# A change to a kernel

A Trainium2 kernel in Tile. Each change is traced through the code before it is run; then its result is given, and at the end why.

## The inputs

From the reference program:

~~~python
D_MODEL = 1024
BATCH = 1
SEQ = 512
DEPTH = 1
D_MIX = D_MODEL
D_CONV = D_MIX // 2
D_ATTN = D_MIX - D_CONV
CONV_WIDTH = 3
CONV_GROUPS = 8
HEAD_DIM = 64
V_DIM = 2 * HEAD_DIM
N_HEADS = D_ATTN // V_DIM
Q_WIDTH = N_HEADS * 2 * HEAD_DIM
D_IN = 3 * D_CONV + 2 * Q_WIDTH + N_HEADS * V_DIM
Q_BLOCK = 128
N_EXPERT_GROUPS = 4
EXPERTS_PER_GROUP = 8
TOP_K = 2
D_EXPERT = D_MODEL // 2
EPS = 1e-6
kernel_name = "hymba_conv_diffattn_hmoe_layer"
_drawn_inputs = setup_inputs
def setup_inputs(seed: int = 0) -> dict:
    key = jax.random.key(seed)
    ks = jax.random.split(key, 20)
    f32 = jnp.float32
    G, E, F = N_EXPERT_GROUPS, EXPERTS_PER_GROUP, D_EXPERT
    def nrm(k, shape, scale):
        return jax.random.normal(k, shape, f32) * scale
    return {
        "x": nrm(ks[0], (BATCH, SEQ, D_MODEL), 1.0),
        "attn_norm_g": 1.0 + nrm(ks[1], (DEPTH, D_MODEL), 0.02),
        "w_in": nrm(ks[2], (DEPTH, D_MODEL, D_IN), D_MODEL ** -0.5),
        "conv_w": nrm(ks[3], (DEPTH, CONV_WIDTH, D_CONV), CONV_WIDTH ** -0.5),
        "conv_out_g": 1.0 + nrm(ks[4], (DEPTH, D_CONV), 0.02),
        "q_norm_g": 1.0 + nrm(ks[5], (DEPTH, HEAD_DIM), 0.02),
        "k_norm_g": 1.0 + nrm(ks[6], (DEPTH, HEAD_DIM), 0.02),
        "lambda_q1": nrm(ks[7], (DEPTH, HEAD_DIM), 0.1),
        "lambda_k1": nrm(ks[8], (DEPTH, HEAD_DIM), 0.1),
        "lambda_q2": nrm(ks[9], (DEPTH, HEAD_DIM), 0.1),
        "lambda_k2": nrm(ks[10], (DEPTH, HEAD_DIM), 0.1),
        "attn_subln_g": 1.0 + nrm(ks[11], (DEPTH, V_DIM), 0.02),
        "w_out": nrm(ks[12], (DEPTH, D_MIX, D_MODEL), D_MIX ** -0.5),
        "ffn_norm_g": 1.0 + nrm(ks[13], (DEPTH, D_MODEL), 0.02),
        "w_router_group": nrm(ks[14], (DEPTH, D_MODEL, G), D_MODEL ** -0.5),
        "w_router_expert": nrm(ks[15], (DEPTH, D_MODEL, G * E), D_MODEL ** -0.5),
        "w_exp_gate": nrm(ks[16], (DEPTH, G, E, D_MODEL, F), D_MODEL ** -0.5),
        "w_exp_up": nrm(ks[17], (DEPTH, G, E, D_MODEL, F), D_MODEL ** -0.5),
        "w_exp_down": nrm(ks[18], (DEPTH, G, E, F, D_MODEL), F ** -0.5),
    }
def setup_inputs(seed=0):
    import zlib
    import numpy as np
    out = dict(_drawn_inputs(seed))
    spreads = {}
    factors = {'conv_out_g': 9.578,
     'q_norm_g': 2.965,
     'k_norm_g': 3.057,
     'lambda_q2': 4.067,
     'lambda_k2': 6.71,
     'attn_subln_g': 11.789,
     'lambda_q1': 8.0,
     'lambda_k1': 8.0,
     'ffn_norm_g': 5.679}
    for name, (base, spread) in spreads.items():
        noise = np.random.default_rng([zlib.crc32(name.encode()), seed]).standard_normal(out[name].shape)
        drawn = base * np.exp(spread * noise) if base else spread * noise
        out[name] = __import__('jax').numpy.asarray(drawn.astype(out[name].dtype))
    for name, factor in factors.items():
        out[name] = (out[name] * factor).astype(out[name].dtype)
    return out
~~~

## The kernel

This version passes the check below. Parts that the changes do not touch are left out, as marked.

~~~python
import math
from contextlib import ExitStack
import concourse.bass as bass
import concourse.tile as tile
from concourse import mybir
from concourse._compat import with_exitstack
F32 = mybir.dt.float32
F32R = mybir.dt.float32r
F16 = mybir.dt.float16
BF = mybir.dt.bfloat16
I32 = mybir.dt.int32
AF = mybir.ActivationFunctionType
OP = mybir.AluOpType
AX = mybir.AxisListType
P = 128
D = 1024
S = 512
NT = S // P
KD = D // P
NG = 4
NEG = 8
NE = NG * NEG
FE = 512
SLOTS = 64
NH = 4
HD = 64
EPS = 1e-6
# ... lines 28 to 34 stand in the diff
          ffn_norm_g, w_router_group, w_router_expert, w_exp_gate, w_exp_up, w_exp_down, out):
    nc = tc.nc
    V, A, T = nc.vector, nc.scalar, nc.tensor
    cons = ctx.enter_context(tc.tile_pool(name="cons", bufs=1))
    ring = ctx.enter_context(tc.tile_pool(name="ring", bufs=RING))
    ps_cm = tc.tile_pool(name="ps1", bufs=1, space=bass.MemoryType.PSUM)
    psum = ps_cm.__enter__()
    BANKS = {"A": 2, "K": 2, "S": 2, "T": 1, "O": 1}
    ctx.enter_context(tc.manual_schedule())
    def bank(tag, name, shape=(P, 512)):
        return psum.tile(list(shape), F32, name=name, tag=tag, bufs=BANKS[tag])
    def rtile(name, shape, dt=F32):
        return ring.tile(list(shape), dt, name=name, tag="w")
    def bc(ap, n):
        return ap.to_broadcast(n)
    c1_cm = tc.tile_pool(name="c1", bufs=1, reuse_waits="tile")
    c1 = c1_cm.__enter__()
    ws_cm = tc.tile_pool(name="ws", bufs=2, side="right", reuse_waits="tile")
    ws = ws_cm.__enter__()
    pt_cm = tc.tile_pool(name="pt", bufs=1, reuse_waits="tile")
    pt = pt_cm.__enter__()
    pq_cm = tc.tile_pool(name="pq", bufs=1, reuse_waits="tile")
    pq = pq_cm.__enter__()
    tiles = []
# ... lines 59 to 72 left out
    def load_w(n):
        while n_loaded[0] <= min(n, len(tiles) - 1):
# ... lines 75 to 77 left out
            raws[i] = ws.tile([P, nk, ncol], F32, name="raw", tag="raw", bufs=3)
            nc.sync.dma_start(raws[i], w[0].rearrange("(k p) f -> p k f", p=P)[:, k0:k0 + nk, c0:c0 + ncol])
    def split_w(i):
        if i < N_END:
            _, k0, nk, c0, ncol = tiles[i]
            his[i] = ws.tile([P, nk, ncol], F32R, name="whi", tag="whi")
            los[i] = ws.tile([P, nk, ncol], F32R, name="wlo", tag="wlo")
            A.activation(his[i], raws[i], AF.Copy)
            if i < 4:
                split_lo(i)
            else:
                add(chain(True), 0 if i < 12 else 2, split_lo, i, key=("lo", i))
    def split_lo(i):
        V.tensor_sub(los[i], raws.pop(i), his[i].bitcast(F32))
        load_w(i + 3)
    def split(hi, lo, raw):
        A.activation(hi, raw, AF.Copy)
        V.tensor_sub(lo, raw, hi.bitcast(F32))
    def mm3(o, lh, ll, rh, rl, start, stop):
        T.matmul(o, lh, rh, start=start, stop=False)
        T.matmul(o, lh, rl, start=False, stop=False)
        T.matmul(o, ll, rh, start=False, stop=stop)
    A.preload_act_table_set("natural_log_exp_and_others")
    y = cons.tile([P, NT, D], F32, name="y")
    xr = x[0].rearrange("(c p) d -> p c d", p=P)
    ga = pq.tile([8, P], F32, name="ga")
    nc.sync.dma_start(ga, attn_norm_g.rearrange("o (k p) -> (o k) p", p=P))
    for i in range(4):
        nc.sync.dma_start(y[:, :, 256 * i:256 * i + 256], xr[:, :, 256 * i:256 * i + 256])
        if i < 3:
            load_w(i)
    jp = pq.tile([P, P], I32, name="jp")
    nc.gpsimd.iota(jp, pattern=[[1, P]], base=0, channel_multiplier=-1)
    gst = pq.tile([27, P], F32, name="gst")
    G = nc.gpsimd
    G.dma_start(gst[0:4], conv_out_g.rearrange("o (k p) -> (o k) p", p=P))
    G.dma_start(gst[4:16], conv_w.rearrange("o w (k p) -> (o w k) p", p=P))
    G.dma_start(gst[16:17], attn_subln_g)
    for r, g in ((17, q_norm_g), (18, k_norm_g)):
# ... lines 117 to 124 stand in the diff
    wr = ring.tile([P, KD, NG + NE], F32, name="wr", tag="w")
    qk_raw = {b: rtile(f"qk{b}", [P, NT, 512]) for b in range(2)}
    G.dma_start(wr[:, :, 0:NG], w_router_group[0].rearrange("(k p) g -> p k g", p=P))
    G.dma_start(wr[:, :, NG:], w_router_expert[0].rearrange("(k p) g -> p k g", p=P))
# ... lines 129 to 134 stand in the diff
    G.iota(prio32, pattern=[[-1, NE]], base=NE, channel_multiplier=0, allow_small_or_imprecise_dtypes=True)
    eidx = cons.tile([P, NE], F32, name="eidx")
    G.iota(eidx, pattern=[[1, NE]], base=0, channel_multiplier=0,
           allow_small_or_imprecise_dtypes=True)
    idf = cons.tile([P, P], F32, name="idf")
    V.tensor_scalar(idf, jp, 0.0, None, op0=OP.is_equal)
    eps = cons.tile([P, 1], F32, name="eps")
    V.memset(eps, EPS)
    def rsqrt(dst, src, scale, pool, n, via=None):
        v = pool.tile([P, n], F32, name="rv", bufs=2)
        z = pool.tile([P, n], F32, name="rz", bufs=2)
        V.tensor_scalar(v, src, scale, EPS, op0=OP.mult, op1=OP.add)
        A.activation(z, v, AF.Ln)
        A.activation(z, z, AF.Exp, scale=-0.5)
        V.scalar_tensor_tensor(v, v, -0.5, z, op0=OP.mult, op1=OP.mult)
        V.tensor_mul(v, v, z)
        V.scalar_tensor_tensor(dst, v, 1.5, z, op0=OP.add, op1=OP.mult)
    tick = [0]
    chains = []
    def chain(first=False):
        c = {"items": [], "last": tick[0]}
        chains.insert(0 if first else len(chains), c)
# ... lines 157 to 159 left out
    def emit(c):
        c["items"].pop(0)[1]()
        c["last"] = tick[0]
    def drain(n):
        for c in list(chains):
            while n and c["items"] and tick[0] - c["last"] >= c["items"][0][0]:
# ... lines 166 to 169 left out
    def upto(key):
        for c in chains:
            while any(k == key for _, _, k in c["items"]):
# ... lines 173 to 181 left out
    def fill(n):
        for _ in range(n):
            if step(gen) == 0:
                return
    gT = cons.tile([P, 35], F32, name="gT")
    pg = bank("A", "pg")
    T.transpose(pg[:, 0:8], ga, idf[0:8, 0:8])
    V.tensor_copy(gT[:, 0:8], pg[:, 0:8])
    ssq = cons.tile([P, NT, 2], F32, name="ssq")
    rstd = cons.tile([P, NT], F32, name="rstd")
    xh = [rtile(f"xh{i}", [P, 4, S], F32R) for i in range(2)]
    xl = [rtile(f"xl{i}", [P, 4, S], F32R) for i in range(2)]
    def x_transposed(k):
        p = bank("SSTO"[k % 4], "pxt", (P, NT, P))
        for c in range(NT):
            T.transpose(p[:, c], y[:, c, k * P:(k + 1) * P], idf)
        p = p.rearrange("p a b -> p (a b)")
        h, l = xh[k // 4][:, k % 4], xl[k // 4][:, k % 4]
        A.activation(h, p, AF.Copy, scale=gT[:, k:k + 1])
        V.scalar_tensor_tensor(l, p, gT[:, k:k + 1], h.bitcast(F32), op0=OP.mult, op1=OP.subtract)
# ... lines 202 to 207 left out
    blk = pt.tile([P, P], F32, name="blk")
    tri = cons.tile([P, P], BF, name="tri")
    onesb = cons.tile([P, P], BF, name="onesb")
    wrg = c1.tile([P, KD, NG + NE], F32, name="wrg")
    g_sub = cons.tile([P, 1], F32, name="g_sub")
    g_q = cons.tile([P, 1], F32, name="g_q")
    nlam = cons.tile([P, 1], F32, name="nlam")
    le2 = cons.tile([P, 2], F32, name="le2")
    g_conv = gT[:, 8:12]
# ... lines 217 to 222 stand in the diff
        G.memset(onesb, 1.0)
        G.memset(onesf, 1.0)
        G.memset(blk, 0.0)
        G.memset(blk[0:HD, 0:HD], 1.0)
        G.memset(blk[HD:P, HD:P], 1.0)
    def consts_b():
        p = bank("T", "pg2")
        T.transpose(p[:, 0:27], gst, idf[0:27, 0:27])
        V.tensor_copy(gT[:, 8:35], p[:, 0:27])
        V.tensor_scalar(g_sub, gT[:, 24:25], 1.0 - LAM0, None, op0=OP.mult)
        V.tensor_scalar(g_q, gT[:, 25:26], HD ** -0.5, None, op0=OP.mult)
    def consts_c():
        lp = lt[:, :, 0]
        V.tensor_mul(lp, lt[:, :, 0], lt[:, :, 1])
        V.tensor_reduce(le2, lp, axis=AX.X, op=OP.add)
        A.activation(le2, le2, AF.Exp)
        V.tensor_sub(nlam, le2[:, 1:2], le2[:, 0:1])
        V.tensor_scalar(nlam, nlam, LAM0, None, op0=OP.subtract)
        V.tensor_mul(wrg, wr, bc(gT[:, 27:35, None], [P, KD, NG + NE]))
    def x_squares(c):
        scr = pq.tile([P, D], F32, name="scr")
        A.activation(scr, y[:, c], AF.Square, accum_out=ssq[:, c, 0:1])
    rb = pt.tile([P, S], F32, name="rb")
    r2b = pt.tile([P, S], F32, name="r2b")
# ... lines 247 to 250 left out
    def rows_diag():
        dg.append(pq.tile([P, NT, P], F32, name="dg"))
        V.tensor_tensor(dg[0], bc(idf[:, None, :], [P, NT, P]), bc(rstd[:, :, None], [P, NT, P]), op=OP.mult)
    def rows_bcast(tag):
        p = bank(tag, "prb", (P, NT, P))
        for c in range(NT):
            T.matmul(p[:, c], onesf, dg[0][:, c], start=True, stop=True)
        p = p.rearrange("p a b -> p (a b)")
        A.activation(rb, p, AF.Copy)
        A.activation(r2b, p, AF.Square)
    def evac_qk(b, p, c):
        q = qk_raw[b][:, c]
        A.activation(q, p, AF.Copy, scale=rstd[:, c:c + 1])
    def squares_qk(b, c):
        sq = pq.tile([P, 512], F32, name="sq", bufs=2)
        A.activation(sq, qk_raw[b][:, c], AF.Square)
        V.tensor_reduce(hs[:, b, c], sq.rearrange("p (h d) -> p h d", d=HD), axis=AX.X, op=OP.add)
# ... lines 268 to 271 left out
    def dup_qk(b, m):
        d = dups[b, m] = pq.tile([P, NT, 2, HD], F32, name="dup", bufs=2)
        src = qk_raw[b][:, :, m * HD:(m + 1) * HD]
        r = hs[:, b, :, m]
        for s, eng in enumerate((G, V)):
            eng.tensor_tensor(d[:, :, s], src, bc(r[:, :, None], [P, NT, HD]), op=OP.mult)
    banks_t = {}
    def trans_qk(b, m, tag):
        p = banks_t[b, m] = bank(tag, "pst", (P, NT, P))
        d = dups.pop((b, m))
        for c in range(NT):
            T.transpose(p[:, c], d[:, c].rearrange("p a b -> p (a b)"), idf)
    def stack_qk(b, m):
        if (b, 'h') not in stack:
            stack[b, 'h'] = [rtile(f"st{b}h{i}", [P, 4, S], F32R) for i in range(2)]
            if b:
                stack[b, 'l'] = [rtile(f"st{b}l{i}", [P, 4, S], F32R) for i in range(2)]
        p = banks_t.pop((b, m)).rearrange("p a b -> p (a b)")
        h = stack[b, 'h'][m // 4][:, m % 4]
        A.activation(h, p, AF.Copy, scale=g_k if b else g_q)
        if b:
            V.scalar_tensor_tensor(stack[b, 'l'][m // 4][:, m % 4], p, g_k, h.bitcast(F32), op0=OP.mult,
                                   op1=OP.subtract)
        else:
            V.scalar_tensor_tensor(h[HD:P], p[HD:P], g_q[HD:P], h[HD:P].bitcast(F32), op0=OP.mult,
                                   op1=OP.subtract)
    def evac_v(p, c):
        if c == 0:
            vt.append(rtile("v", [P, NT, 512]))
        if c % 2:
            V.tensor_scalar(vt[0][:, c], p, rstd[:, c:c + 1], None, op0=OP.mult)
        else:
            A.activation(vt[0][:, c], p, AF.Copy, scale=rstd[:, c:c + 1])
# ... lines 305 to 367 left out
        G.tensor_tensor(l, conv[e], h.bitcast(F32), op=OP.subtract)
# ... lines 369 to 372 left out
    def stream():
        i = 0
        for b in range(3):
            banks = four(b)
            for kk in range(4):
                upto(("lo", i))
                split_w(i + 1)
                for k in range(2):
                    kg = 2 * kk + k
                    for c in range(NT):
                        ts = slice(c * P, (c + 1) * P)
# ... lines 384 to 429 left out
        def out_tile(i, jj, o, first, last):
            for j in range(2):
# ... lines 432 to 434 left out
                for c in range(NT):
                    ts = slice(c * P, (c + 1) * P)
# ... lines 437 to 475 left out
    def softmax_a(h, i):
        n = (i + 1) * P
        s = att[h, i]
        nm = pc.tile([P, 2], F32, name="nm", bufs=2)
        l = pc.tile([P, 2], F32, name="l", bufs=2)
        pp = pc.tile([P, 2, S], F32, name="pp", bufs=2)
        for m in range(2):
            V.tensor_reduce(nm[:, m:m + 1], s[m][:, :n], axis=AX.X, op=OP.max, negate=True)
            A.activation(pp[:, m, :n], s[m][:, :n], AF.Exp, bias=nm[:, m:m + 1], accum_out=l[:, m:m + 1])
        att[h, i] = (pp, l)
    def softmax_b(h, i):
        n = (i + 1) * P
        pp, l = att[h, i]
        if i == 0:
            ho[h, 'c2'] = pc.tile([P, NT, 2], F32, name="hc", bufs=2)
            ho[h, 'c'] = ho[h, 'c2'][:, :, 0]
        rl = ho[h, 'c2'][:, i]
        V.reciprocal(rl, l)
        V.scalar_tensor_tensor(l[:, 1:2], l[:, 0:1], rl[:, 1:2], nlam, op0=OP.mult, op1=OP.mult)
        V.scalar_tensor_tensor(pp[:, 0, :n], pp[:, 1, :n], l[:, 1:2], pp[:, 0, :n], op0=OP.mult, op1=OP.add)
    def a_transposed(h, i):
        pp, _ = att[h, i]
        p = bank("T", "pat", (P, NT, P))
        for c in range(i + 1):
            T.transpose(p[:, c], pp[:, 0, c * P:(c + 1) * P], idf)
        aT = att[h, i] = pc.tile([P, NT, P], F32, name="aT")
        A.activation(aT[:, :i + 1], p[:, :i + 1], AF.Copy)
    def av(h, i):
        aT = att.pop((h, i))
        if i == 0:
            upto(("os", h - 1))
            ho[h] = bank("O", "pav", (P, NT, P))
            ho[h, 'r'] = pc.tile([P, NT], F32, name="ro", bufs=2)
        for c in range(i + 1):
            T.matmul(ho[h][:, i], aT[:, c], vt[0][:, c, h * P:(h + 1) * P], start=(c == 0), stop=(c == i))
    def o_squares(h, i):
        so = pc.tile([P, P], F32, name="so", bufs=2)
        A.activation(so, ho[h][:, i], AF.Square, scale=ho[h, 'c'][:, i:i + 1], accum_out=ho[h, 'r'][:, i:i + 1])
# ... lines 514 to 516 left out
    def o_scale(h):
        on = ho[h, 'n'] = pc.tile([P, NT, P], F32, name="on")
        V.tensor_mul(on, ho[h], bc(ho[h, 'r'][:, :, None], [P, NT, P]))
    def o_transposed(h):
        p = bank("T", "pot", (P, NT, P))
        for i in range(NT):
            T.transpose(p[:, i], ho[h, 'n'][:, i], idf)
        p = p.rearrange("p a b -> p (a b)")
        mhj, mlj = mixed(4 + h)
        A.activation(mhj, p, AF.Copy, scale=g_sub)
        V.scalar_tensor_tensor(mlj, p, g_sub, mhj.bitcast(F32), op0=OP.mult, op1=OP.subtract)
    oc = {}
    def after_av(h, i):
        if i == 0:
            oc[h] = chain()
        add(oc[h], 1, o_squares, h, i)
        if i == NT - 1:
            add(oc[h], 1, o_norm, h)
            add(oc[h], 3, o_scale, h, key=("os", h))
            add(oc[h], 2, o_transposed, h, key=("ot", h))
# ... lines 537 to 539 left out
    pc_cm = tc.tile_pool(name="pc", bufs=1, reuse_waits="tile")
# ... lines 541 to 553 left out
        prev = u
    a_transposed(*prev)
    fill(3)
    av(*prev)
    after_av(*prev)
    fill(18)
    flush()
    pc_cm.__exit__(None, None, None)
# ... lines 562 to 567 stand in the diff
        load_w(N_END + j)
        split(w1h[:, 2 * j:2 * j + 2], w1l[:, 2 * j:2 * j + 2], raws.pop(N_END + j))
    def h_add(c, half, p):
        ys = y[:, c, half * 512:(half + 1) * 512]
        V.tensor_add(ys, ys, p)
        sq = po.tile([P, 512], F32, name="hsq")
        A.activation(sq, ys, AF.Square, accum_out=ssq[:, c, half:half + 1])
    hT = {}
    prs = []
    rc = chain()
    def h_transposed(c, hf):
        if not prs:
            prs.append(bank("A", "pr", (P, NT, NG + NE)))
        p = bank("K", "pht", (P, 4, P))
        for j in range(4):
            k = 4 * hf + j
            T.transpose(p[:, j], y[:, c, k * P:(k + 1) * P], idf)
        hT[c, hf] = po.tile([P, 4, P], F32, name="hT", bufs=2)
        A.activation(hT[c, hf], p, AF.Copy)
    def router(c, hf):
        for j in range(4):
            k = 4 * hf + j
            T.matmul(prs[0][:, c], hT[c, hf][:, j], wrg[:, k], start=(c == 0 and k == 0),
                     stop=(c == NT - 1 and k == KD - 1), skip_group_check=True)
# ... lines 592 to 607 stand in the diff
        mat = (w_exp_gate, w_exp_up)[j % 2] if j < 4 else w_exp_down
        src = mat[0].rearrange("g e a b -> (g e) a b")
        src = src[e] if isinstance(e, int) else src[bass.ds(e, 1)].rearrange("o a b -> (o a) b")
# ... lines 611 to 618 stand in the diff
        i = slot[0] % (RING + MORE)
        slot[0] += 1
        t = rtile("we", [P, *shape]) if i < RING else moe.tile([P, *shape], F32, name="wm", tag=f"wm{i}")
        nc.sync.dma_start(t, src)
        return t
    def pump(limit):
        while loaded[0] < len(pieces) and loaded[0] - consumed[0] < limit:
# ... lines 626 to 634 stand in the diff
        n = rstd[:, c:c + 1]
        v = rtt("hv", 2, bufs=2)
        z = rtt("hz", 1, bufs=2)
        V.tensor_add(v[:, 0:1], ssq[:, c, 0:1], ssq[:, c, 1:2])
        yield
        V.tensor_scalar(v[:, 0:1], v[:, 0:1], 1.0 / D, EPS, op0=OP.mult, op1=OP.add)
        A.activation(z, v[:, 0:1], AF.Ln)
        A.activation(z, z, AF.Exp, scale=-0.5)
        yield
        V.scalar_tensor_tensor(v[:, 1:2], v[:, 0:1], -0.5, z, op0=OP.mult, op1=OP.mult)
        yield
        V.tensor_mul(v[:, 0:1], v[:, 1:2], z)
# ... lines 647 to 665 stand in the diff
    oh2 = rtt("oh2", NT, NE)
    ohm = rtt("ohm", NT, NE, dt=BF)
    rm = rtt("rm", NT, 6)
    def top1(w, v, mx, mp, prio):
        V.tensor_reduce(mx, v, axis=AX.X, op=OP.max)
        yield
        V.scalar_tensor_tensor(w, v, mx, prio, op0=OP.is_equal, op1=OP.mult)
        yield
        V.tensor_reduce(mp, w, axis=AX.X, op=OP.max)
        yield
    def route(c):
        m = [rm[:, c, i:i + 1] for i in range(6)]
        w4 = rtt("w4", NG, bufs=2)
        pen = rtt("pen", NG, bufs=2)
        w32 = rtt("w32", NE, bufs=2)
        d32 = rtt("d32", NE, bufs=2)
        lg = prs[0][:, c, 0:NG]
        yield from top1(w4, lg, m[0], m[1], prio4)
        V.tensor_scalar(pen, w4, m[1], 1.0, op0=OP.is_equal, op1=OP.subtract)
        yield
        V.scalar_tensor_tensor(d32.rearrange("p (g e) -> p g e", g=NG), bc(pen[:, :, None], [P, NG, NEG]), 3.0e38,
                               prs[0][:, c, NG:].rearrange("p (g e) -> p g e", g=NG), op0=OP.mult, op1=OP.add)
        yield
        yield from top1(w32, d32, m[2], m[3], prio32)
        V.tensor_scalar(oh1[:, c], w32, m[3], None, op0=OP.is_equal)
        yield
        V.scalar_tensor_tensor(d32, oh1[:, c], -3.0e38, d32, op0=OP.mult, op1=OP.add)
        yield
        yield from top1(w32, d32, m[4], m[5], prio32)
        V.scalar_tensor_tensor(ohm[:, c], w32, m[5], oh1[:, c], op0=OP.is_equal, op1=OP.add)
        yield
    pps = []
    def positions(c):
        if not pps:
# ... lines 700 to 736 stand in the diff
            yield
    def advance(g, n):
        for _ in range(n):
            next(g, 0)
    tails = [tail(c) for c in range(NT)]
    def out_rest(c, js):
        ts = slice(c * P, (c + 1) * P)
        for j in js:
            mhj, mlj = mixed(j)
            mm3(ob[1][c], mhj[:, ts], mlj[:, ts], w1h[:, j - 4], w1l[:, j - 4], False, j == KD - 1)
    out_rest(0, (4,))
    for c in range(NT):
        out_rest(c, (5,))
        if c:
            router(c - 1, 1)
            advance(tails[c - 1], 9)
        out_rest(c, (6, 7))
# ... lines 754 to 779 stand in the diff
    pump(RING + MORE)
    def gates():
        eg4 = rtt("eg4", NT, NG)
        V.tensor_sub(dg4, prs[0][:, :, 0:NG], bc(rm[:, :, 0, None], [P, NT, NG]))
        V.tensor_sub(m2, rm[:, :, 4], rm[:, :, 2])
        V.tensor_sub(oh2, ohm, oh1)
        V.tensor_mul(dg4, dg4, bc(rstd[:, :, None], [P, NT, NG]))
        V.tensor_mul(m2, m2, rstd)
# ... lines 788 to 791 left out
        gate = rtt("gate", NT)
        V.tensor_reduce(gate, eg4, axis=AX.X, op=OP.add)
        V.reciprocal(gate, gate)
        w12 = rtt("w12", 2, NT)
        V.tensor_scalar(w12[:, 0], e2, 1.0, None, op0=OP.add)
        V.reciprocal(w12[:, 0], w12[:, 0])
        V.tensor_mul(w12[:, 0], w12[:, 0], gate)
        V.tensor_mul(w12[:, 1], w12[:, 0], e2)
# ... lines 800 to 865 stand in the diff
            V.scalar_tensor_tensor(nt, cnt, float(SLOTS * j), nt, op0=OP.is_gt, op1=OP.add)
        V.tensor_copy(inc[:, 0], nt)
        a = 0
        for sh in (1, 2, 4, 8, 16):
            V.tensor_copy(inc[:, 1 - a, 0:sh], inc[:, a, 0:sh])
            V.tensor_add(inc[:, 1 - a, sh:], inc[:, a, sh:], inc[:, a, :NE - sh])
            a = 1 - a
        V.tensor_copy(tot, inc[:, a, NE - 1:NE])
        V.memset(it, 0.0)
        return inc[:, a]
    def lt_(name, *shape, dt=F32):
        return lp.tile([P] + list(shape), dt, name=name)
    oc = out[0].rearrange("(c p) d -> p c d", p=P)
    def overflow(inc):
        n = nc.values_load(tot[0:1, 0:1], min_val=0, max_val=NE)
        with tc.For_i(0, n, 1):
            le = lt_("le", NE)
            ei = lt_("ei", 1)
            eb = lt_("eb", 1)
            V.tensor_scalar(le, inc, it, None, op0=OP.is_le)
            V.tensor_reduce(ei, le, axis=AX.X, op=OP.add)
            V.tensor_mul(le, le, nt)
            V.tensor_reduce(eb, le, axis=AX.X, op=OP.add)
            V.tensor_sub(eb, it, eb)
            V.tensor_scalar(eb, eb, 1.0, float(SLOTS), op0=OP.add, op1=OP.mult)
            V.tensor_scalar(it, it, 1.0, None, op0=OP.add)
            eint = lt_("eint", 1, dt=I32)
            V.tensor_copy(eint, ei)
            dyn = nc.sync.value_load(eint[0:1, 0:1], min_val=0, max_val=NE - 1)
            w = [load_piece(dyn, j) for j in range(6)]
# ... lines 896 to 1044 stand in the diff
        'w_exp_gate', 'w_exp_up', 'w_exp_down']
_OUTS = [((1, 512, 1024), 'float32')]
def kernel(**inputs):
    import numpy as _np
    import concourse.bacc as _bacc
    import concourse.tile as _tile
    from concourse import mybir as _mybir
    from concourse.bass_utils import run_bass_kernel_spmd as _run
    nc = _bacc.Bacc("TRN2", target_bir_lowering=False, num_devices=1)
    arrays, args = {}, []
    for name in _INS:
# ... lines 1056 to 1059 left out
        args.append(nc.dram_tensor(f"in_{name}_dram", a.shape, _mybir.dt.from_np(a.dtype), kind="ExternalInput").ap())
    for i, (shape, dtype) in enumerate(_OUTS):
        dt = _mybir.dt.from_np(_np.dtype(dtype))
        args.append(nc.dram_tensor(f"out_{i}_dram", shape, dt, kind="ExternalOutput").ap())
# ... lines 1064 to 1068 left out
~~~

## The check

Each version is built for the chip and then run in the instruction-level simulator with its race detector on. The run must end, and the outputs must be finite and agree with the reference within bounds. A version can fail by a data race, a semaphore race, a deadlock, NaN or inf, wrong values, a read of memory that it has not written, or a refusal by the build. The simulator fills memory that was never written with NaN and refuses most reads of bytes that still belong to an earlier tile. Tile gives a tile its slot at its first write; tiles of one tag take their slots in the order in which the code first writes them, while other ready work may be reordered; a deadlock over slots is found when the kernel is built.

## Change 1, to the kernel above

~~~diff
--- before.py
+++ after.py
@@ -28,7 +28,8 @@
 LAM0 = 0.8 - 0.6 * math.exp(0.0)
 RING = 16
 MORE = 1
-UP = 4096.0
+NONE = 2047
+PAIRS = NE // 2
 @with_exitstack
 def layer(ctx: ExitStack, tc: tile.TileContext, x, attn_norm_g, w_in, conv_w, conv_out_g,
           q_norm_g, k_norm_g, lambda_q1, lambda_k1, lambda_q2, lambda_k2, attn_subln_g, w_out,
@@ -117,8 +118,6 @@
         for h in range(2):
             G.dma_start(gst[r:r + 1, h * HD:(h + 1) * HD], g)
     G.dma_start(gst[19:27], ffn_norm_g.rearrange("o (k p) -> (o k) p", p=P))
-    gf = cons.tile([P, KD], F32, name="gf")
-    G.dma_start(gf, ffn_norm_g.rearrange("o (p k) -> (o p) k", k=KD))
     lt = ring.tile([P, 2, 2, HD], F32, name="lt", tag="w")
     for i, l in enumerate((lambda_q1, lambda_k1, lambda_q2, lambda_k2)):
         G.dma_start(lt[:, i // 2, i % 2, :], bass.AP(tensor=l.tensor, offset=l.offset, ap=[[0, P], [1, HD]]))
@@ -129,6 +128,9 @@
     slots = cons.tile([P, SLOTS], F32, name="slots")
     G.iota(slots, pattern=[[1, SLOTS]], base=1, channel_multiplier=0,
            allow_small_or_imprecise_dtypes=True)
+    tokcol = cons.tile([P, NT], F32, name="tokcol")
+    G.iota(tokcol, pattern=[[P, NT]], base=-NONE, channel_multiplier=1, allow_small_or_imprecise_dtypes=True)
+    tok16 = cons.tile([P, NT], F16, name="tok16")
     prio4 = cons.tile([P, NG], F32, name="prio4")
     G.iota(prio4, pattern=[[-1, NG]], base=NG, channel_multiplier=0, allow_small_or_imprecise_dtypes=True)
     prio32 = cons.tile([P, NE], F32, name="prio32")
@@ -217,6 +219,7 @@
     g_cw = gT[:, 12:24]
     g_k = gT[:, 26:27]
     def consts_a():
+        V.tensor_copy(tok16, tokcol)
         V.tensor_scalar(idb, jp, 0.0, None, op0=OP.is_equal)
         V.tensor_scalar(maskb, jp, 0.0, -3.0e38, op0=OP.is_gt, op1=OP.mult)
         V.tensor_scalar(tri, jp, 0.0, None, op0=OP.is_gt)
@@ -562,6 +565,8 @@
     pt_cm.__exit__(None, None, None)
     po_cm = tc.tile_pool(name="po", bufs=1, reuse_waits="tile")
     po = po_cm.__enter__()
+    gfb = po.tile([P, D], F32, name="gfb")
+    A.dma_start(gfb, bass.AP(tensor=ffn_norm_g.tensor, offset=ffn_norm_g.offset, ap=[[0, P], [1, D]]))
     w1h = po.tile([P, 4, 512], F32R, name="w1h")
     w1l = po.tile([P, 4, 512], F32R, name="w1l")
     def split_rest(j):
@@ -592,16 +597,19 @@
     fill(1000)
     flush()
     ws_cm.__exit__(None, None, None)
-    hp = ctx.enter_context(tc.tile_pool(name="hp", bufs=1, side="right", reuse_waits="tile"))
-    hh = hp.tile([P, NT, KD, P], F32R, name="hh")
-    hl = hp.tile([P, NT, KD, P], F16, name="hl")
     kp = ctx.enter_context(tc.tile_pool(name="kp", bufs=1, side="right", reuse_waits="tile"))
     comb = kp.tile([P, NT, NE], F32, name="comb")
     posm = kp.tile([P, NT, NE], F32, name="posm")
     cnt = kp.tile([P, NE], F32, name="cnt")
     rt_cm = tc.tile_pool(name="rt", bufs=1, side="right", reuse_waits="tile")
     rt = rt_cm.__enter__()
-    pieces = [(e, j) for e in range(NE) for j in range(6)]
+    pieces = []
+    for q in range(PAIRS):
+        pieces += [(2 * q, j) for j in range(4)]
+        if q:
+            pieces += [(2 * q - 2 + h, 4 + j) for j in range(2) for h in range(2)]
+        pieces += [(2 * q + 1, j) for j in range(4)]
+    pieces += [(NE - 2 + h, 4 + j) for j in range(2) for h in range(2)]
     loaded, consumed, slot = [0], [0], [0]
     wt = {}
     def w_src(e, j):
@@ -611,8 +619,6 @@
         if j < 4:
             return src.rearrange("(p k) f -> p k f", k=KD)[:, 4 * (j // 2):4 * (j // 2) + 4], (4, 512)
         src = src.rearrange("(p k) f -> p k f", k=4)
-        if isinstance(e, int) and e == NE - 1:
-            return src[:, :, 512 * (j - 4):512 * (j - 4) + 512], (4, 512)
         return src[:, 2 * (j - 4):2 * (j - 4) + 2], (2, 1024)
     def load_piece(e, j):
         src, shape = w_src(e, j)
@@ -626,9 +632,9 @@
             wt[pieces[loaded[0]]] = load_piece(*pieces[loaded[0]])
             loaded[0] += 1
     pump(RING - 4)
-    r4 = cons.tile([P, NT], F32, name="r4")
-    gfu = cons.tile([P, KD], F32, name="gfu")
-    V.tensor_scalar(gfu, gf, 1.0 / UP, None, op0=OP.mult)
+    dram = ctx.enter_context(tc.tile_pool(name="dram", bufs=1, space=bass.MemoryType.DRAM))
+    hrow = dram.tile([S, D], F32, name="hrow")
+    crow = dram.tile([S, NE], F32, name="crow")
     def rtt(name, *shape, dt=F32, bufs=1):
         return rt.tile([P] + list(shape), dt, name=name, bufs=bufs)
     def h_norm(c):
@@ -647,19 +653,11 @@
         yield
         V.scalar_tensor_tensor(n, v[:, 0:1], 1.5, z, op0=OP.add, op1=OP.mult)
         yield
-        V.tensor_scalar(r4[:, c:c + 1], n, UP, None, op0=OP.mult)
-        yield
         t = po.tile([P, KD, P], F32, name="ht")
-        k = KD if c < NT - 1 else 4
-        A.activation(t, hsrc(c), AF.Copy, scale=r4[:, c:c + 1])
-        A.activation(hh[:, c], t, AF.Copy)
-        G.tensor_tensor(hl[:, c, 0:k], t[:, 0:k], hh[:, c, 0:k].bitcast(F32), op=OP.subtract)
-        yield
-    def hsrc(c):
-        return y[:, c].rearrange("p (q k) -> p k q", k=KD)
-    def h_low(c, k, n):
-        V.scalar_tensor_tensor(hl[:, c, k:k + n], hsrc(c)[:, k:k + n], r4[:, c:c + 1],
-                               hh[:, c, k:k + n].bitcast(F32), op0=OP.mult, op1=OP.subtract)
+        V.scalar_tensor_tensor(t, y[:, c].rearrange("p (q k) -> p k q", k=KD), n,
+                               gfb.rearrange("p (q k) -> p k q", k=KD), op0=OP.mult, op1=OP.mult)
+        A.dma_start(hrow[c * P:(c + 1) * P, :], t.rearrange("p k q -> p (k q)"))
+        yield
     dg4 = rtt("dg4", NT, NG)
     m2 = rtt("m2", NT)
     oh1 = rtt("oh1", NT, NE)
@@ -700,37 +698,11 @@
             pps.append(bank("A", "ppos", (P, NT + 1, NE)))
         for cc in range(c + 1):
             T.matmul(pps[0][:, c], tri if cc == c else onesb, ohm[:, cc], start=(cc == 0), stop=(cc == c))
-    ohr = [None]
-    ohf = [None]
-    def one_hot_tiles(pool, n=4):
-        ohr[0] = pool.tile([P, NT, n, SLOTS], F32R, name=f"oh{n}")
-        ohf[0] = pool.tile([P, NT, n, SLOTS], F16, name=f"ohf{n}")
-    def one_hot(pos, n, c):
-        V.tensor_tensor(ohr[0][:, c, 0:n], bc(slots[:, None, :], [P, n, SLOTS]),
-                        bc(pos[:, c, :, None], [P, n, SLOTS]), op=OP.is_equal)
-        A.activation(ohf[0][:, c, 0:n], ohr[0][:, c, 0:n].bitcast(F32), AF.Copy)
     def place(c):
         V.scalar_tensor_tensor(posm[:, c], pps[0][:, c], 1.0, ohm[:, c], op0=OP.add, op1=OP.mult)
-        one_hot(posm[:, :, 0:4], 4, c)
-    gb = []
-    def gather_part(ks, cs, n, first, last):
-        for k in ks:
-            for c in cs:
-                o = gb[k // 2][:, k % 2, :n * SLOTS]
-                T.matmul(o, hh[:, c, k], ohr[0][:, c, 0:n], start=(first and k % 2 == 0 and c == cs[0]), stop=False,
-                         skip_group_check=True)
-                T.matmul(o, hl[:, c, k], ohf[0][:, c, 0:n], start=False,
-                         stop=(last and k % 2 == 1 and c == cs[-1]), skip_group_check=True)
-    xg = [None]
-    def gather_out(k2, n):
-        g, m = xg[0], n * SLOTS
-        k = 2 * k2
-        A.activation(g[:, k, :m], gb[k2][:, 0, :m], AF.Copy, scale=gfu[:, k:k + 1])
-        V.tensor_scalar(g[:, k + 1, :m], gb[k2][:, 1, :m], gfu[:, k + 1:k + 2], None, op0=OP.mult)
-    one_hot_tiles(kp)
     def tail(c):
         gn, gr = h_norm(c), route(c)
-        for g in (gn, gr, gn, gr, gr, gr, gn, gr, gn, gr, gn, gr, gn, gr, gn, gr):
+        for g in (gn, gr, gn, gr, gr, gr, gn, gr, gn, gr, gn, gr, gn, gr):
             next(g)
             yield
         for _ in gr:
@@ -754,26 +726,18 @@
         h_add(c, 1, ob[1][c])
         if c < NT - 1:
             out_rest(c + 1, (4,))
-        else:
-            gb.extend(bank(t, "pxg", (P, 2, 4 * SLOTS)) for t in "SSTO")
-            gather_part(range(2), (0,), 4, True, False)
         h_transposed(c, 1)
         if c > 1:
             positions(c - 2)
             place(c - 2)
         if c:
             advance(tails[c - 1], 50)
-    gather_part(range(2, KD), (0,), 4, True, False)
     router(NT - 1, 1)
-    gather_part(range(KD), (1,), 4, False, False)
-    advance(tails[3], 6)
     positions(NT - 2)
     place(NT - 2)
-    gather_part(range(KD), (2,), 4, False, False)
     advance(tails[3], 50)
     positions(NT - 1)
     place(NT - 1)
-    h_low(3, 4, 4)
     po_cm.__exit__(None, None, None)
     c1_cm.__exit__(None, None, None)
     moe = ctx.enter_context(tc.tile_pool(name="moe", bufs=1, reuse_waits="tile"))
@@ -800,66 +764,99 @@
         V.tensor_mul(oh1, oh1, bc(w12[:, 0, :, None], [P, NT, NE]))
         V.tensor_mul(oh2, oh2, bc(w12[:, 1, :, None], [P, NT, NE]))
         V.tensor_add(comb, oh1, oh2)
-    def gather_k2(k2, n):
-        gb[k2] = bank("B", "pxg", (P, 2, 4 * SLOTS))
-        gather_part((2 * k2, 2 * k2 + 1), range(NT), n, True, True)
-        gather_out(k2, n)
-    def gate_up(w, es, p, ks):
-        for k in ks:
-            l = xg[0][:, k, es * SLOTS:(es + 1) * SLOTS]
-            T.matmul(p[0:SLOTS], l, w[2 * (k // 4)][:, k % 4], start=(k == 0), stop=(k == KD - 1))
-            T.matmul(p[SLOTS:P], l, w[2 * (k // 4) + 1][:, k % 4], start=(k == 0), stop=(k == KD - 1))
-    def activate(p):
-        t = moe.tile([P, FE], F32, name="act")
-        sil, act = t[SLOTS:P], t[0:SLOTS].rearrange("s (c q) -> s c q", c=4)
-        A.activation(sil, p[0:SLOTS], AF.Silu)
-        V.tensor_mul(act.rearrange("s c q -> s q c"), sil.rearrange("s (q c) -> s q c", c=4),
-                     p[SLOTS:P].rearrange("s (q c) -> s q c", c=4))
-        return act
-    def spread(es):
-        p = bank("A", "pst2", (SLOTS, NT, P))
+        A.dma_start(crow.rearrange("(c p) e -> p c e", p=P), comb)
+    HS = (slice(0, SLOTS), slice(SLOTS, P))
+    vcol = kp.tile([P, PAIRS], F32, name="vcol")
+    tokrow = kp.tile([P, S], F32, name="tokrow")
+    G.iota(tokrow, pattern=[[1, S]], base=-NONE, channel_multiplier=0, allow_small_or_imprecise_dtypes=True)
+    rows, cws = {}, {}
+    def one_hot(pos, n):
+        oh = moe.tile([P, NT, n, SLOTS], F16, name="oh", tag="oh")
+        V.tensor_tensor(oh, bc(slots[:, None, None, :], [P, NT, n, SLOTS]),
+                        bc(pos[:, :, :, None], [P, NT, n, SLOTS]), op=OP.is_equal)
+        return oh.rearrange("p c n s -> p c (n s)")
+    def index(oh, v, tag):
+        m = oh.shape[-1]
+        p = bank(tag, "pi", (P, 2))
         for c in range(NT):
-            T.transpose(p[:, c], ohr[0][:, c, es].bitcast(F32), idf)
-        s = moe.tile([P, NT, P], F32R, name="S", bufs=2)
-        A.activation(s[0:SLOTS], p, AF.Copy)
-        A.activation(s[SLOTS:P], p, AF.Copy)
-        return s
-    def down_t(act):
-        p = bank("A", "pat2", (P, 4, SLOTS))
+            T.matmul(p[0:m, 0:1], oh[:, c], tok16[:, c:c + 1], start=(c == 0), stop=(c == NT - 1))
+        i = moe.tile([P, 1], I32, name="idx", tag="idx", bufs=2)
+        V.tensor_scalar(i[0:m], p[0:m, 0:1], float(NONE), None, op0=OP.add)
+        V.tensor_copy(v, p[0:m, 0:1])
+        return i
+    def fetch(i, m):
+        x = moe.tile([P, KD, P], F32, name="xr", tag="xr", bufs=2)
+        w = moe.tile([P, NE], F32, name="cw", tag="cw", bufs=3)
+        fetch_rows(x, i, m)
+        return x, w
+    def fetch_rows(x, i, m):
+        G.indirect_dma_start(out=x[0:m].rearrange("p k q -> p (k q)"), out_offset=None, in_=hrow[:, :],
+                             in_offset=bass.IndirectOffsetOnAxis(ap=i[0:m, 0:1], axis=0),
+                             bounds_check=S - 1, oob_is_err=False)
+    def fetch_gates(w, i, m):
+        G.indirect_dma_start(out=w[0:m], out_offset=None, in_=crow[:, :],
+                             in_offset=bass.IndirectOffsetOnAxis(ap=i[0:m, 0:1], axis=0),
+                             bounds_check=S - 1, oob_is_err=False)
+    def prepare(q, tag="A"):
+        i = index(one_hot(posm[:, :, 2 * q:2 * q + 2], 2), vcol[:, q:q + 1], tag)
+        rows[q], cws[q] = fetch(i, P)
+        return i
+    def turned(x, m, tag="A"):
+        xt = moe.tile([P, KD, P], F32, name="xt", tag="xt", bufs=2)
+        for k2 in range(2):
+            p = bank(tag, "pxt2", (P, 4, P))
+            for j in range(4):
+                T.transpose(p[:, j, 0:m], x[0:m, 4 * k2 + j], idf[0:m, 0:m])
+            if k2:
+                V.tensor_copy(xt[:, 4 * k2:4 * k2 + 4, 0:m], p[:, :, 0:m])
+            else:
+                A.activation(xt[:, 4 * k2:4 * k2 + 4, 0:m], p[:, :, 0:m], AF.Copy)
+        return xt
+    def gate_up(w, x, h, p):
+        for k in range(KD):
+            l = x[:, k, HS[h]]
+            T.matmul(p[HS[1 - h]], l, w[2 * (k // 4)][:, k % 4], start=(k == 0), stop=(k == KD - 1))
+            T.matmul(p[HS[h]], l, w[2 * (k // 4) + 1][:, k % 4], start=(k == 0), stop=(k == KD - 1))
+    def activate(act, p, h, w):
+        t = moe.tile([P, FE], F32, name="sil", tag="sil")
+        A.activation(t[HS[h]], p[HS[1 - h]], AF.Silu)
+        V.scalar_tensor_tensor(act[HS[h]].rearrange("s (c q) -> s q c", c=4), t[HS[h]].rearrange("s (q c) -> s q c", c=4),
+                               w, p[HS[h]].rearrange("s (q c) -> s q c", c=4), op0=OP.mult, op1=OP.mult)
+    def down_t(act, m, tag="A"):
+        p = bank(tag, "pat2", (P, 4, P))
         for c in range(4):
-            T.transpose(p[:, c], act[:, c], idf[0:SLOTS, 0:SLOTS])
-        aT = moe.tile([P, 4, SLOTS], F32, name="aT2")
-        A.activation(aT, p, AF.Copy)
+            T.transpose(p[:, c, 0:m], act[0:m, c * P:(c + 1) * P], idf[0:m, 0:m])
+        aT = moe.tile([P, 4, P], F32, name="aT2", tag="aT2")
+        A.activation(aT[:, :, 0:m], p[:, :, 0:m], AF.Copy)
         return aT
-    def down(w, aT):
-        p = bank("A", "pdn")
+    def down(ws2, aT):
+        p = [bank("D", "pdn") for _ in range(2)]
         for c in range(4):
             for hf in range(2):
-                T.matmul(p[hf * SLOTS:(hf + 1) * SLOTS], aT[:, c],
-                         w[4 + c // 2][:, c % 2, hf * 512:(hf + 1) * 512], start=(c == 0), stop=(c == 3))
+                for h in range(len(ws2)):
+                    T.matmul(p[hf][HS[h]], aT[:, c, HS[h]], ws2[h][c // 2][:, c % 2, hf * 512:(hf + 1) * 512],
+                             start=(c == 0), stop=(c == 3))
         return p
-    def down_cols(wd, aT, n):
-        p = bank("A", "pdh", (P, n // 2))
-        for c in range(4):
-            for q in range(2):
-                T.matmul(p[q * SLOTS:(q + 1) * SLOTS], aT[:, c], wd[:, c, q * n // 2:(q + 1) * n // 2],
-                         start=(c == 0), stop=(c == 3))
-        return p
-    def r_tile():
-        return moe.tile([P, 2, 512], F32R, name="R", tag="R")
-    def down_split(p, r):
-        lo, hi = slice(0, SLOTS), slice(SLOTS, P)
-        for a, hf in ((lo, 0), (hi, 1)):
-            A.activation(r[a, hf], p[a], AF.Copy)
-        for a, b, hf in ((lo, hi, 0), (hi, lo, 1)):
-            V.tensor_sub(r[b, hf], p[a], r[a, hf].bitcast(F32))
-        return r
-    def combine(s, r, col, i):
-        c, half = i % NT, i // NT
-        p = bank("B", "pcb")
-        T.matmul(p, s[:, c], r[:, half], start=True, stop=True)
-        ys = y[:, c, half * 512:(half + 1) * 512]
-        V.scalar_tensor_tensor(ys, p, col[:, c:c + 1], ys, op0=OP.mult, op1=OP.add)
+    def down_split(p, m):
+        rh = moe.tile([P, 2, 512], F32R, name="rh", tag="rh", bufs=2)
+        rl = moe.tile([P, 2, 512], F32R, name="rl", tag="rl", bufs=2)
+        for hf in range(2):
+            A.activation(rh[0:m, hf], p[hf][0:m], AF.Copy)
+            V.tensor_sub(rl[0:m, hf], p[hf][0:m], rh[0:m, hf].bitcast(F32))
+        return rh, rl
+    def select(v, m):
+        s = moe.tile([P, S], F32R, name="sel", tag="sel", bufs=2)
+        V.tensor_scalar(s[0:m], tokrow[0:m], v, None, op0=OP.is_equal)
+        return s
+    def combine(parts, m, c, hf):
+        p = bank("C", "pcb")
+        ts = slice(c * P, (c + 1) * P)
+        last = len(parts) - 1
+        for n, (s, rh, rl) in enumerate(parts):
+            T.matmul(p, s[0:m, ts], rh[0:m, hf], start=(n == 0), stop=False)
+            T.matmul(p, s[0:m, ts], rl[0:m, hf], start=False, stop=(n == last))
+        ys = y[:, c, hf * 512:(hf + 1) * 512]
+        V.tensor_add(ys, ys, p)
     def overflow_count():
         V.tensor_scalar(nt, cnt, float(SLOTS), None, op0=OP.is_gt)
         for j in range(2, S // SLOTS):
@@ -896,149 +893,95 @@
             V.tensor_scalar(le, eidx, ei, None, op0=OP.is_equal)
             t32 = lt_("t32", NT, NE)
             pcol = lt_("pcol", NT)
-            ccol = lt_("ccol", NT)
             V.tensor_mul(t32, posm, bc(le[:, None, :], [P, NT, NE]))
             V.tensor_reduce(pcol, t32, axis=AX.X, op=OP.add)
             V.tensor_scalar(pcol, pcol, eb, None, op0=OP.subtract)
-            V.tensor_mul(t32, comb, bc(le[:, None, :], [P, NT, NE]))
-            V.tensor_reduce(ccol, t32, axis=AX.X, op=OP.add)
-            one_hot_tiles(lp, 1)
+            v = lt_("v", 1)
+            i = index(one_hot(pcol[:, :, None], 1), v[0:SLOTS], "A")
+            x, cw = fetch(i, SLOTS)
+            fetch_gates(cw, i, SLOTS)
+            wcol = lt_("wcol", 1)
+            V.tensor_mul(le[0:SLOTS], le[0:SLOTS], cw[0:SLOTS])
+            V.tensor_reduce(wcol[0:SLOTS], le[0:SLOTS], axis=AX.X, op=OP.add)
+            xt = turned(x, SLOTS)
+            p = bank("G", "pgu")
+            gate_up(w, xt, 0, p)
+            act = moe.tile([P, FE], F32, name="act", tag="act", bufs=2)
+            activate(act, p, 0, wcol[0:SLOTS])
+            r = down_split(down([w[4:6]], down_t(act, SLOTS)), SLOTS)
+            s = select(v[0:SLOTS], SLOTS)
             for c in range(NT):
-                one_hot(pcol[:, :, None], 1, c)
-            xg[0] = moe.tile([P, KD, SLOTS], F32, name="xg1", tag="R")
-            for k2 in range(KD // 2):
-                gather_k2(k2, 1)
-            p = bank("G", "pgu")
-            gate_up(w, 0, p, range(KD))
-            act = activate(p)
-            s = spread(0)
-            r = down_split(down(w, down_t(act)), r_tile())
-            for i in range(2 * NT):
-                combine(s, r, ccol, i)
+                for hf in range(2):
+                    combine([(s, *r)], SLOTS, c, hf)
             nc.sync.dma_start(oc, y)
-    xg[0] = moe.tile([P, KD, 4 * SLOTS], F32, name="xg")
-    for k2 in range(KD // 2):
-        gather_part((2 * k2, 2 * k2 + 1), (3,), 4, False, True)
-        gather_out(k2, 4)
+    for _ in range(2):
+        G.memset(moe.tile([P, KD, P], F32, name="xr", tag="xr", bufs=2), 0.0)
+    for _ in range(3):
+        G.memset(moe.tile([P, NE], F32, name="cw", tag="cw", bufs=3), 0.0)
+    i0 = prepare(0)
     for cc in range(NT):
         T.matmul(pps[0][:, NT], onesb, ohm[:, cc], start=(cc == 0), stop=(cc == NT - 1))
     V.tensor_copy(cnt, pps[0][:, NT])
+    xts = {0: turned(rows.pop(0), P, "K")}
     gates()
-    w = [wt.pop((0, j)) for j in range(6)]
-    p = bank("K", "pgu")
-    gate_up(w, 0, p, range(KD))
-    act = activate(p)
-    consumed[0] += 4
-    pump(RING + MORE)
+    fetch_gates(cws[0], i0, P)
+    i1 = prepare(1)
+    fetch_gates(cws[1], i1, P)
     ps_cm.__exit__(None, None, None)
     psum = ctx.enter_context(tc.tile_pool(name="ps2", bufs=2, space=bass.MemoryType.PSUM, reuse_waits="tile"))
-    BANKS = {"G": 2, "A": 3, "B": 3}
+    BANKS = {"G": 2, "A": 2, "D": 2, "C": 2}
     rt_cm.__exit__(None, None, None)
     lp = ctx.enter_context(tc.tile_pool(name="lp", bufs=1, side="right", reuse_waits="tile"))
     nt = lp.tile([P, NE], F32, name="nt")
     inc = lp.tile([P, 2, NE], F32, name="inc")
     tot = lp.tile([P, 1], I32, name="tot")
     it = lp.tile([P, 1], F32, name="it")
-    DIRECT = 16
-    todo = {}
-    def combines(e, a, b):
-        if e in todo:
-            for i in range(a, b):
-                combine(*todo[e], comb[:, :, e], i)
-            if b == 2 * NT:
-                todo.pop(e)
-    def next_batch(e):
-        one_hot_tiles(kp)
-        for c in range(NT):
-            one_hot(posm[:, :, e + 1:e + 5], 4, c)
     def used(n):
         consumed[0] += n
         pump(RING + MORE)
-    def down_all(w, aT, s, e):
-        p = down(w, aT)
-        used(2)
-        todo[e] = (s, down_split(p, r_tile()))
-    ss = {0: spread(0)}
-    ready = (0, w, act)
-    for e in range(1, NE):
-        es = e % 4
-        last = e == NE - 1
-        if es:
-            w = [wt.pop((e, j)) for j in range(6)]
-            p = bank("G", "pgu")
-        else:
-            xg[0] = moe.tile([P, KD, 4 * SLOTS], F32, name="xg")
-            gather_k2(0, 4)
-            gather_k2(1, 4)
-            aT = down_t(ready[2])
-            combines(e - 2, 4, 6)
-            gather_k2(2, 4)
-            combines(e - 2, 6, 8)
-            down_all(ready[1], aT, ss.pop(e - 1), e - 1)
-            ready = None
-            gather_k2(3, 4)
-            w = [wt.pop((e, j)) for j in range(6)]
-            p = bank("G", "pgu")
-        for k in range(KD):
-            gate_up(w, es, p, (k,))
-            if k == 0:
-                combines(e - 2, 4, 6)
-            elif k == 1:
-                if ready:
-                    aT = down_t(ready[2])
-                combines(e - 2, 6, 8)
-            elif k == 2:
-                if ready:
-                    down_all(ready[1], aT, ss.pop(e - 1), e - 1)
-            elif k == 3:
-                used(2)
-                ss[e] = spread(es)
-            elif k == 4:
-                if es == 3 and not last:
-                    next_batch(e)
-            if e <= DIRECT and k > 4:
-                combines(e - 1, *((0, 2), (2, 3), (3, 4))[k - 5])
-            elif last and k == 3:
-                combines(e - 1, 0, 5)
-            elif e > DIRECT and k > 2:
-                if not last:
-                    combines(e - 1, *((0, 2), (2, 3), (3, 4), (4, 5), (5, 5))[k - 3])
-        act = activate(p)
-        if e > DIRECT:
-            combines(e - 1, 5, 8)
-        used(2)
-        if e == 4:
+    acts, parts = {}, {}
+    def expert(e):
+        q, h = e // 2, e % 2
+        if not h:
+            acts[q] = moe.tile([P, FE], F32, name="act", tag="act", bufs=2)
+        p = bank("G", "pgu")
+        gate_up([wt.pop((e, j)) for j in range(4)], xts[q], h, p)
+        used(4)
+        activate(acts[q], p, h, cws[q][HS[h], e:e + 1])
+    def down_pair(q, aT):
+        p = down([[wt.pop((2 * q + h, 4 + j)) for j in range(2)] for h in range(2)], aT)
+        used(4)
+        parts[q] = (select(vcol[:, q:q + 1], P), *down_split(p, P))
+    def combine_all(qs):
+        for c in range(NT):
+            for hf in range(2):
+                combine([parts[q] for q in qs], P, c, hf)
+        for q in qs:
+            parts.pop(q)
+    for q in range(PAIRS):
+        expert(2 * q)
+        if q:
+            aT = down_t(acts.pop(q - 1), P)
+        if q + 1 < PAIRS:
+            xts[q + 1] = turned(rows.pop(q + 1), P)
+        if q + 2 < PAIRS:
+            i = prepare(q + 2)
+            fetch_gates(cws[q + 2], i, P)
+        if q:
+            down_pair(q - 1, aT)
+        expert(2 * q + 1)
+        if q == 1:
             inc = overflow_count()
-        ready = (e, w, act)
-        if DIRECT <= e < NE - 1 and es < 3:
-            combines(e - 1, 4, 8)
-            down_all(w, down_t(act), ss.pop(e), e)
-            ready = None
-    s = ss.pop(NE - 1)
-    aT = down_t(act)
-    pd = [down_cols(w[4 + i], aT, 512) for i in range(2)]
-    r = r_tile()
-    yt = moe.tile([P, NT, 512], F32, name="yt", tag="xg")
-    def last_split(i):
-        down_split(pd[i], r[:, i].rearrange("p (a b) -> p a b", a=2))
-    def last_combine(i, c):
-        p = bank("G" if c == 3 else "B", "pcb")
-        ys = y[:, c, 512 * i:512 * i + 512]
-        T.matmul(p, s[:, c], r[:, i], start=True, stop=True)
-        if c < 2 + i:
-            V.scalar_tensor_tensor(ys, p, comb[:, c, NE - 1:NE], ys, op0=OP.mult, op1=OP.add)
-        else:
-            t = yt[:, c - 2 if i == 0 else 2]
-            A.activation(t, p, AF.Copy, scale=comb[:, c, NE - 1:NE])
-            G.tensor_tensor(ys, ys, t, op=OP.add)
-        nc.sync.dma_start(oc[:, c, 512 * i:512 * i + 512], ys)
-    last_split(0)
-    for c in (0, 2, 1, 3):
-        last_combine(0, c)
-        if c == 0:
-            last_split(1)
-    for c in (0, 3, 1, 2):
-        last_combine(1, c)
+        if q and q % 2 == 0:
+            combine_all((q - 2, q - 1))
+        elif q == PAIRS - 1:
+            combine_all((q - 1,))
+    q = PAIRS - 1
+    down_pair(q, down_t(acts.pop(q), P))
+    for c in range(NT):
+        for hf in range(2):
+            combine([parts[q]], P, c, hf)
+            nc.sync.dma_start(oc[:, c, 512 * hf:512 * hf + 512], y[:, c, 512 * hf:512 * hf + 512])
     overflow(inc)
 _INS = ['x', 'attn_norm_g', 'w_in', 'conv_w', 'conv_out_g', 'q_norm_g', 'k_norm_g', 'lambda_q1', 'lambda_k1',
         'lambda_q2', 'lambda_k2', 'attn_subln_g', 'w_out', 'ffn_norm_g', 'w_router_group', 'w_router_expert',
~~~

### Trace

1. Hunks in order.
- Constants: `UP` goes; `NONE = 2047` and `PAIRS = 16` come.
- `gf` goes. `tokcol` (F32) and `tok16` (F16) join `cons`, and `consts_a` copies one to the other.
- `gfb` [P, 1024] joins `po`, loaded by `A.dma_start`.
- `hh`, `hl` and pool `hp` go. `pieces` is reordered by pairs. Each down piece is now (2, 1024).
- DRAM tiles `hrow`, `crow` are new. `h_norm` ends in a multiply and a DMA to `hrow`; the interleave in `tail` is shorter.
- The one-hot gather through PSUM tags S, T, O goes.
- The MoE helpers are replaced: `index`, `fetch`, `turned`, `gate_up`, `down`, `select`, `combine`. New `moe` tags are oh, idx, xr, cw, xt, sil, rh, rl, sel, beside `act` and `aT2`.
- The overflow body and main loop are rewritten. `prepare(0)` is issued while `ps1` is open; `ps2` becomes G2 A2 D2 C2.

2. Are the index values exact? `tokcol` is `128c + p - 2047`, from -2047 to -1536, all integers below 2048 in magnitude, so exact in fp16. Each filled slot has one nonzero product in an FP32 sum. Adding 2047 gives the token; an empty slot gives 2047, above `bounds_check=S - 1`. `tok16` is written in `consts_a` before `index` reads it. This closes.

3. Do empty slots contribute? `vcol` is 0 there, while `tokrow` spans -2047 to -1536, so `select` gives an all-zero row. Any finite row cancels. The two `xr` and three `cw` slots are memset first, so old contents are finite. The skipped rows of a later `xr` tile do rely on bytes put there by an earlier tile, and `T.transpose(p[:, j, 0:m], x[0:m, ...])` reads them. Whether the checker counts the whole `out` operand of an indirect DMA as written is not shown, so this stays a possible fault only.

4. Layouts. `t[k, q] = y[8q + k]`, with `gfb` viewed alike; `hrow` stores `(k q)`. `turned` puts q on partitions, matching the weight view `(p k)` with k=8. `act` column `128c + q` holds F index `4q + c`, matching the down view with k=4. Right.

5. Engines and partitions. For h=0 gate goes to PSUM 64..127 and up to 0..63; `activate` writes `t[0:64]` from `p[64:128]`. The VectorE op reads `t[HS[h]]`, `w` and `p[HS[h]]`, with both SBUF operands starting on the same quadrant and one tensor in PSUM. G touches only SBUF and DRAM. `down` runs two accumulation groups in one bank on different quadrants; the Trainium skill's PSUM page states that `first_mm` clears only the quadrants written, so they are independent.

6. Space, in bytes. Let R be `ring` (16 x 8192) plus `cons`.
- Old peak with `po` open: `po` 26624 (w1h, w1l 16384; hsq 2048; hT 4096; ht 4096), `wrg` 1152, `hp` 24576, one-hot tiles 6144, `kp` 1152, `rt` about 2400: R + 62048.
- New with `ws` still open: `po` 30720, `wrg` 1152, `ws` 7 x 4096 = 28672: R + 60544.
- New in `moe`: wm 8192, oh 1024, idx 64, xr 8192, cw 384, xt 8192, sil 2048, act 4096, aT2 2048, rh 8192, rl 8192, sel 4096 = 54720; `kp` 3264; `rt` about 2400: R + 60384.
`cons` does not grow (`gf`, `gfu`, `r4` leave; `tokcol`, `tok16` enter). Both new peaks lie under one that fitted.

7. Weight ring. Pieces run (0,0..3), (1,0..3), (2,0..3), (0,4), (1,4), (0,5), (1,5), (3,0..3). Consumption is expert 0, 1, 2, `down_pair(0)`, expert 3, four at a time. A middle trip q=8 uses expert 16, `down_pair(7)`, expert 17, in list order. The tail is `down_pair(15)`. Totals agree at 192.

8. Main-loop slots. `xt`: q and q+1 live, 2 slots. `xr`: q+1 is transposed before q+2 is fetched. `cw`: at most q, q+1, q+2, 3 slots. `rh`/`rl`/`sel`: at q=2 parts 0 and 1 exist and are combined; at q=3 part 2 is made; at q=15 part 14 is combined alone, then part 15. Never above two. This closes.

9. DRAM order. The four `hrow` writes precede `prepare(0)`; `crow` is written at the end of `gates()`, before `fetch_gates(cws[0], i0, P)`. These are pool tiles, so the writes and the indirect reads carry dependencies.

10. PSUM tags in `ps1`: is a slot of "A" free for `prepare(0)`? `BANKS` gives `"A": 2`. The first is `prs.append(bank("A", "pr", ...))`, the second `pps.append(bank("A", "ppos", ...))`. Both are made once and live on. The removed code took S, T, O for the gather and "K" for `pgu`, never a third "A" there. Now `i0 = prepare(0)` uses the default `tag="A"`, and `index` runs `p = bank(tag, "pi", (P, 2))` with its first write a matmul.

11. Who still needs the two older tiles at that point?
- `ppos`: `T.matmul(pps[0][:, NT], onesb, ...)` and `V.tensor_copy(cnt, pps[0][:, NT])`, both written after `prepare(0)`.
- `pr`: `V.tensor_sub(dg4, prs[0][:, :, 0:NG], ...)`, inside `gates()`, also after it.
In written order TensorE holds the `pi` matmul at its head, waiting for a release. The `ppos` matmuls stand behind it on the same engine. `gates()` on VectorE stands behind `V.tensor_scalar(i[0:m], p[0:m, 0:1], ...)`, which needs `pi`. Neither bank can be released, so the wait closes on itself.

12. Can reordering escape it? The `ppos` matmuls and the `cnt` copy do not depend on `pi`, so a scheduler free to move them ahead would free one bank. The kernel enters `tc.manual_schedule()` before all this, and its interleaving is written by hand with `fill`, `drain` and `advance`, which points to program order being kept. The body of that mode is not printed, so this remains the chief uncertainty. `prepare(1)`, after `gates()`, has no such trouble.

13. Weighing. Arithmetic, layout, ring order and space close. The slot wait on "A" is met first, at build; the stale rows of step 3 would come later. The forecast is a deadlock over the two "A" banks, held by `pr` and `ppos` when `prepare(0)` asks for a third, less likely a pass if ready work may overtake.

Verdict before the run: it deadlocks (chance of passing: 33 in 100).

### Result

The version deadlocked.

~~~text
DeadlockException: Deadlock detected!
Tile pi_2425 (needed by I-2426, InstMatmult from kernel.py::782) is waiting for a slot of tag 'A' of pool 'ps1' (bufs=2); all of that tag's slots are held by ppos_2280, pr_2017.
Tile we_2529 (needed by I-2530, InstDMACopy from kernel.py::628) is waiting for a slot of tag 'w' of pool 'ring' (bufs=16); all of that tag's slots are held by we_2122, we_2124, we_2126, we_2128, we_2130, we_2132, we_2134, we_2136, we_2138, we_2140, we_2142, we_2144, we_2400, we_2402, we_2404, we_2406.
If the tiles on a line above must be live at the same time, raise bufs= for their tag or give some of them another tag.
  line 1007, in kernel: with _tile.TileContext(nc) as tc:
~~~

## Trying a fix

Steps 10 and 11 found this: `pi_2425` asks tag 'A' of `ps1` (bufs=2) for a third slot beside `pr_2017` and `ppos_2280`. `we_2529` waits behind it for unconsumed weights. `prepare(0)` needs a tag whose earlier tiles are finished; "K" is one.

~~~diff
--- before.py
+++ after.py
@@ -919,5 +919,5 @@
     for _ in range(3):
         G.memset(moe.tile([P, NE], F32, name="cw", tag="cw", bufs=3), 0.0)
-    i0 = prepare(0)
+    i0 = prepare(0, "K")
     for cc in range(NT):
         T.matmul(pps[0][:, NT], onesb, ohm[:, cc], start=(cc == 0), stop=(cc == NT - 1))
~~~

The printed "K" tiles before this point are the `pht` banks, freed by their copies, so `pi` gets a slot. It is read twice, then freed for `turned`. The `cnt` copy then frees `ppos`, and `gates()` frees `pr`, before `prepare(1)` needs more than one "A" bank. Weight loads resume after expert 0. No PSUM is added. The remaining risk is the skipped rows of the indirect fetches, which only the run can judge. Chance of passing: 86 in 100.

The patched version passed the check.

The run confirms that `prepare(0, "K")` cures the fault and that `prepare(1)` can stay on "A"; the patched version was not run on a chip. No hunk is undone, though `pi` now shares the two "K" banks with `turned`. "needs more than one 'A' bank" is false: `prepare(1)` asks for one. That no other "K" tile was live rested partly on left-out lines. Tag "S", which the removed gather used at about this point, looks like another choice.

## Why change 1 failed

The deciding rule is that a tile waits while all slots of its tag are held, as the message reports; a slot comes free only after the last use of its tile. Before the change no third "A" tile was first written in `ps1` while uses of `pr` and `ppos` were still to come: the gather took S, T and O, and the first expert's `pgu` took "K".

On a chip. The build stops while the instructions are being ordered, so no program exists and nothing reaches a chip.

The trace in hindsight. The forecast was right. Steps 10 and 11 decided it and hold. The recounted sums agree: 54720 bytes in `moe`, R + 60544 against R + 62048, and 192 pieces. Step 6 took the `ws` tile shapes from lines that were partly left out. Step 12 guessed at `manual_schedule()`; the result settles that no overtaking freed a bank. Step 12's claim that `prepare(1)` has no such trouble is borne out, since the patched version leaves it on "A" and passed. Step 3 raised stale rows in `xr` as a possible fault; the patched version keeps those lines and passed the check. Step 13 did not foresee the ring line of the message, which was secondary: it went with the first once the bank was supplied.

To carry over. When a helper with a default PSUM tag is moved or added, count the tiles of that tag still live there, including those with accesses written after the call, against the tag's `bufs`. If the count is full and each of the held tiles has a later access that must wait, by engine order that is kept or by data, for work needing the new tile, expect a slot cycle. One held tile that can reach its last use without that work is enough to avoid it.
